# A change to a kernel

A Trainium2 kernel in Tile. Each change is traced through the code before it is run; then its result is given, and at the end why.

## The reference

~~~python
import jax, jax.numpy as jnp
from jax import lax
import numpy as np
D_MODEL = 2048
BATCH = 1
SEQ = 256
DEPTH = 1
CHUNK = 64
HEAD_DIM = 128
N_HEADS_SB = 8
N_HEADS_CA = 8
W_SB = N_HEADS_SB * HEAD_DIM
W_CA = N_HEADS_CA * HEAD_DIM
LEFT_CHUNKS = 8
BAND = (LEFT_CHUNKS + 1) * CHUNK
REL_CLIP = 128
N_REL = REL_CLIP + CHUNK
Q_BLOCK = 128
D_FF = -(-8 * D_MODEL // (3 * 256)) * 256
D_PLE = 256
EPS = 1e-6
NEG = -1e30
IN_COLS = 3 * W_SB + 3 * W_CA + 2 * D_MODEL
kernel_name = "hybrid_stickbreak_chunkrel_block"
def rmsnorm(x, g):
    xf = x.astype(jnp.float32)
    y = xf * lax.rsqrt(jnp.mean(xf * xf, axis=-1, keepdims=True) + EPS)
    return (y * g.astype(jnp.float32)).astype(x.dtype)
def stick_breaking_attention(q, k, v):
    B, S, H, Dh = q.shape
    scale = Dh ** -0.5
    outs = []
    for qb in range(S // Q_BLOCK):
        t0 = qb * Q_BLOCK
        t1 = t0 + Q_BLOCK
        kb = k[:, :t1]
        vb = v[:, :t1]
        z = jnp.einsum('bqhd,bkhd->bhqk', q[:, t0:t1], kb).astype(jnp.float32) * scale
        past = jnp.arange(t1)[None, :] < jnp.arange(t0, t1)[:, None]
        log_keep = jnp.where(past, jax.nn.log_sigmoid(-z), 0.0)
        between = lax.cumsum(log_keep, axis=3, reverse=True) - log_keep
        a = jnp.where(past, jnp.exp(jax.nn.log_sigmoid(z) + between), 0.0)
        outs.append(jnp.einsum('bhqk,bkhd->bqhd', a.astype(v.dtype), vb))
    return jnp.concatenate(outs, axis=1)
def chunked_relpos_attention(q, k, v, rel_bias):
    B, S, H, Dh = q.shape
    nc = S // CHUNK
    pad = LEFT_CHUNKS * CHUNK
    scale = Dh ** -0.5
    kp = jnp.pad(k, ((0, 0), (pad, 0), (0, 0), (0, 0)))
    vp = jnp.pad(v, ((0, 0), (pad, 0), (0, 0), (0, 0)))
    qc = jnp.moveaxis(q.reshape(B, nc, CHUNK, H, Dh), 1, 0)
    s_loc = jnp.arange(BAND)[None, :]
    rel = s_loc - (jnp.arange(CHUNK)[:, None] + pad)
    rel_idx = jnp.clip(rel, -REL_CLIP, CHUNK - 1) + REL_CLIP
    bias = rel_bias.astype(jnp.float32)[:, rel_idx]
    def one_chunk(args):
        c, qblk = args
        start = c * CHUNK
        kb = lax.dynamic_slice_in_dim(kp, start, BAND, axis=1)
        vb = lax.dynamic_slice_in_dim(vp, start, BAND, axis=1)
        valid = (start + s_loc) >= pad
        z = jnp.einsum('bqhd,bkhd->bhqk', qblk, kb).astype(jnp.float32) * scale + bias
        w = jax.nn.softmax(jnp.where(valid, z, NEG), axis=-1)
        return jnp.einsum('bhqk,bkhd->bqhd', w.astype(v.dtype), vb)
    out = lax.map(one_chunk, (jnp.arange(nc), qc))
    return jnp.moveaxis(out, 0, 1).reshape(B, S, H, Dh)
def setup_inputs(seed: int = 0) -> dict:
    key = jax.random.key(seed)
    ks = jax.random.split(key, 16)
    f32 = jnp.float32
    def w(k, shape, fan_in):
        return jax.random.normal(k, shape, f32) * fan_in ** -0.5
    def gain(k, shape):
        return 1.0 + 0.05 * jax.random.normal(k, shape, f32)
    return {
        "x": jax.random.normal(ks[0], (BATCH, SEQ, D_MODEL), f32),
        "p": jax.random.normal(ks[1], (DEPTH, BATCH, SEQ, D_PLE), f32),
        "w_in": w(ks[2], (DEPTH, D_MODEL, IN_COLS), D_MODEL),
        "w_sb_out": w(ks[3], (DEPTH, W_SB, D_MODEL), W_SB),
        "w_ca_out": w(ks[4], (DEPTH, W_CA, D_MODEL), W_CA),
        "w_mix_out": w(ks[5], (DEPTH, D_MODEL, D_MODEL), D_MODEL),
        "rel_bias": 0.3 * jax.random.normal(ks[6], (DEPTH, N_HEADS_CA, N_REL), f32),
        "g_mix": gain(ks[7], (DEPTH, D_MODEL)),
        "g_ffn": gain(ks[8], (DEPTH, D_MODEL)),
        "g_ple": gain(ks[9], (DEPTH, D_MODEL)),
        "g_final": gain(ks[10], (D_MODEL,)),
        "w_ffn_in": w(ks[11], (DEPTH, D_MODEL, 2 * D_FF), D_MODEL),
        "w_ffn_out": w(ks[12], (DEPTH, D_FF, D_MODEL), D_FF),
        "w_ple_in": w(ks[13], (DEPTH, D_PLE, D_MODEL), D_PLE),
        "w_ple_gate": w(ks[14], (DEPTH, D_MODEL, D_MODEL), D_MODEL),
    }
def reference(x, p, w_in, w_sb_out, w_ca_out, w_mix_out, rel_bias, g_mix, g_ffn, g_ple, g_final,
              w_ffn_in, w_ffn_out, w_ple_in, w_ple_gate):
    B, S, _ = x.shape
    splits = [W_SB, 2 * W_SB, 3 * W_SB, 3 * W_SB + W_CA, 3 * W_SB + 2 * W_CA, 3 * W_SB + 3 * W_CA,
              3 * W_SB + 3 * W_CA + D_MODEL]
    for i in range(DEPTH):
        h = rmsnorm(x, g_mix[i])
        proj = h @ w_in[i]
        q_sb, k_sb, v_sb, q_ca, k_ca, v_ca, gate_sb, gate_ca = jnp.split(proj, splits, axis=-1)
        y_sb = stick_breaking_attention(q_sb.reshape(B, S, N_HEADS_SB, HEAD_DIM),
                                        k_sb.reshape(B, S, N_HEADS_SB, HEAD_DIM),
                                        v_sb.reshape(B, S, N_HEADS_SB, HEAD_DIM)).reshape(B, S, W_SB)
        y_ca = chunked_relpos_attention(q_ca.reshape(B, S, N_HEADS_CA, HEAD_DIM),
                                        k_ca.reshape(B, S, N_HEADS_CA, HEAD_DIM),
                                        v_ca.reshape(B, S, N_HEADS_CA, HEAD_DIM),
                                        rel_bias[i]).reshape(B, S, W_CA)
        merged = (jax.nn.sigmoid(gate_sb) * (y_sb @ w_sb_out[i])
                  + jax.nn.sigmoid(gate_ca) * (y_ca @ w_ca_out[i]))
        x = x + merged @ w_mix_out[i]
        h = rmsnorm(x, g_ffn[i])
        g_ff, u_ff = jnp.split(h @ w_ffn_in[i], 2, axis=-1)
        x = x + (jax.nn.silu(g_ff) * u_ff) @ w_ffn_out[i]
        h = rmsnorm(x, g_ple[i])
        x = x + jax.nn.sigmoid(h @ w_ple_gate[i]) * (p[i] @ w_ple_in[i])
    return rmsnorm(x, g_final)
_drawn_inputs = setup_inputs
def setup_inputs(seed=0):
    import zlib
    import numpy as np
    out = dict(_drawn_inputs(seed))
    spreads = {}
    factors = {'g_ple': 7.021}
    for name, (base, spread) in spreads.items():
        noise = np.random.default_rng([zlib.crc32(name.encode()), seed]).standard_normal(out[name].shape)
        drawn = base * np.exp(spread * noise) if base else spread * noise
        out[name] = __import__('jax').numpy.asarray(drawn.astype(out[name].dtype))
    for name, factor in factors.items():
        out[name] = (out[name] * factor).astype(out[name].dtype)
    return out
~~~

## The kernel

This version passes the check below.

~~~python
from collections import deque
from contextlib import ExitStack
import concourse.bass as bass
import concourse.tile as tile
from concourse import mybir
from concourse.masks import make_identity
from concourse._compat import with_exitstack
F32 = mybir.dt.float32
F32R = mybir.dt.float32r
AF = mybir.ActivationFunctionType
ALU = mybir.AluOpType
AX = mybir.AxisListType
PSUM = bass.MemoryType.PSUM
P = 128
S = 256
NT = 2
D = 2048
KD = D // P
HEADS = 8
W = HEADS * P
D_FF = 5632
D_PLE = 256
CHUNK = 64
REL_CLIP = 128
N_REL = REL_CLIP + CHUNK
EPS = 1e-6
NEG = -1e30
SCALE = P**-0.5
NB = 512
FB = 256
FF_BLOCKS = [16, 16, 12]
LOAD_AHEAD = 4
SPLIT_AHEAD = 2
@with_exitstack
def block_kernel(ctx: ExitStack, tc: tile.TileContext, x, p, w_in, w_sb_out, w_ca_out, w_mix_out,
                 rel_bias, g_mix, g_ffn, g_ple, g_final, w_ffn_in, w_ffn_out, w_ple_in, w_ple_gate,
                 out):
    nc = tc.nc
    dma_w = nc.sync
    dma_x = nc.gpsimd
    xr = x[0].rearrange("(t p) d -> p t d", p=P)
    outr = out[0].rearrange("(t p) d -> p t d", p=P)
    cp = ctx.enter_context(tc.tile_pool(name="const", bufs=1))
    wp = ctx.enter_context(tc.tile_pool(name="wts", bufs=1))
    dp = ctx.enter_context(tc.tile_pool(name="dram", bufs=1, space=bass.MemoryType.DRAM))
    ps_mm = ctx.enter_context(tc.tile_pool(name="ps_mm", bufs=4, space=PSUM))
    ps_ax = ctx.enter_context(tc.tile_pool(name="ps_ax", bufs=2, space=PSUM))
    def aux(name):
        return ps_ax.tile([P, 1024], F32, tag="ax", name=name)
    nc.scalar.preload_act_table_set("natural_log_exp_and_others")
    def const(name, shape, dt=F32):
        return cp.tile(shape, dt, tag=name, name=name)
    T1 = const("T1", [P, KD, 2, S], F32R)
    T2 = const("T2", [P, KD, 2, S], F32R)
    xT = const("xT", [P, KD, S])
    ident = const("ident", [P, P])
    make_identity(nc, ident)
    ones = const("ones", [P, P])
    nc.gpsimd.memset(ones, 1.0)
    mhalf = const("mhalf", [P, NT])
    nc.gpsimd.memset(mhalf, -0.5)
    pin_d = dp.tile([P, NT, D], F32, tag="pin_d", name="pin_d")
    ext_d = dp.tile([HEADS, P, 384], F32, tag="ext_d", name="ext_d")
    gT = const("gT", [P, 48])
    rbc = const("rbc", [P, S])
    rstd = {n: const(f"rstd_{n}", [P, NT]) for n in ("mix", "ffn", "ple")}
    sqs = const("sqs", [P, 2, S])
    def square_sum(kt, sq):
        if kt == 0:
            nc.gpsimd.tensor_copy(sqs, sq)
        else:
            nc.gpsimd.tensor_tensor(sqs, sqs, sq, ALU.add)
    def norm(n):
        ps = aux("nps")
        for t in range(NT):
            for k in range(2):
                nc.tensor.matmul(ps[:, t : t + 1], sqs[:, k, t * P : (t + 1) * P], ones[:, 0:1],
                                 start=k == 0, stop=k == 1)
        ms = const(f"ms_{n}", [P, NT])
        nc.vector.tensor_scalar(ms, ps[:, :NT], 1.0 / D, EPS, ALU.mult, ALU.add)
        nc.gpsimd.tensor_tensor(rstd[n], ms, mhalf, ALU.pow)
    def broadcast_rstd(n, pool):
        dg = pool.tile([P, S], F32, tag="dg", name="dg")
        for t in range(NT):
            nc.vector.tensor_scalar(dg[:, t * P : (t + 1) * P], ident, rstd[n][:, t : t + 1], None, ALU.mult)
        ps = aux("rps")
        nc.tensor.matmul(ps[:, :S], ones, dg, start=True, stop=True)
        nc.vector.tensor_copy(rbc, ps[:, :S])
    pieces = []
    tasks = deque()
    done = set()
    def run_task():
        name, fn = tasks.popleft()
        fn()
        if name is not None:
            done.add(name)
    def group(kind, wsrc, n0, kts, lhs, post, needs=lambda kt: None, row0=0, keep=None):
        ncol, nk = (NB, 2) if kind == "row" else (FB, 4)
        g = dict(kind=kind, post=post, lhs=lhs, ps=None, keep=keep)
        kts = list(kts)
        for j in range(0, len(kts), nk):
            part = kts[j : j + nk]
            r = (row0 + j) * P
            pieces.append(dict(
                g=g, kts=part, ncol=ncol, first=j == 0, last=j + nk >= len(kts),
                src=wsrc[r : r + len(part) * P, n0 : n0 + ncol].rearrange("(k p) n -> p k n", p=P),
                needs=[k for k in (needs(kt) for kt in part) if k is not None],
            ))
    def load(pc):
        if state["loaded"] < KD // 2:
            xs = slice(state["loaded"] * 2 * P, (state["loaded"] + 1) * 2 * P)
            dma_w.dma_start(xt[:, :, xs], xr[:, :, xs])
        raw = wp.tile([P, 1024], F32, tag="raw", name="raw", bufs=4)
        pc["raw"] = raw
        n = len(pc["kts"]) * pc["ncol"]
        dma_w.dma_start(raw[:, :n].rearrange("p (k n) -> p k n", n=pc["ncol"]), pc["src"])
    def split(pc):
        for k in pc["needs"]:
            while k not in done:
                run_task()
        n = len(pc["kts"]) * pc["ncol"]
        raw = pc.pop("raw")[:, :n]
        if pc["g"]["keep"] is None:
            hi = wp.tile([P, 1024], F32R, tag="hi", name="hi", bufs=3)[:, :n]
            lo = wp.tile([P, 1024], F32R, tag="lo", name="lo", bufs=3)[:, :n]
        else:
            hi, lo = (t[:, pc["kts"][0] * pc["ncol"] :][:, :n] for t in pc["g"]["keep"])
        m = n // 2 if pc is pieces[0] else n
        for c in range(0, n, m):
            nc.scalar.copy(hi[:, c : c + m], raw[:, c : c + m])
            nc.vector.tensor_tensor(lo[:, c : c + m], raw[:, c : c + m], hi.bitcast(F32)[:, c : c + m], ALU.subtract)
        pc["hi"] = hi.rearrange("p (k n) -> p k n", n=pc["ncol"])
        pc["lo"] = lo.rearrange("p (k n) -> p k n", n=pc["ncol"])
    def row_products(ps, lhs, kt, t, hi, lo, a, z):
        xh = lhs[:, kt, 0, t * P : (t + 1) * P]
        xl = lhs[:, kt, 1, t * P : (t + 1) * P]
        nc.tensor.matmul(ps, xh, hi, start=a, stop=False)
        nc.tensor.matmul(ps, xh, lo, start=False, stop=False)
        nc.tensor.matmul(ps, xl, hi, start=False, stop=z)
    def products(pc):
        g = pc["g"]
        if pc["first"]:
            g["ps"] = [ps_mm.tile([P, 512], F32, tag="mm", name=f"mm{t}") for t in range(2)]
        hi, lo, lhs = pc["hi"], pc["lo"], g["lhs"]
        for i, kt in enumerate(pc["kts"]):
            a, z = pc["first"] and i == 0, pc["last"] and i == len(pc["kts"]) - 1
            for t in range(1 if g["keep"] is not None else 2):
                ps = g["ps"][t]
                if g["kind"] == "row":
                    row_products(ps, lhs, kt, t, hi[:, i, :], lo[:, i, :], a, z)
                else:
                    f = slice(t * P, (t + 1) * P)
                    nc.tensor.matmul(ps, hi[:, i, f], lhs[:, kt, :, :].rearrange("p c s -> p (c s)"),
                                     start=a, stop=False)
                    nc.tensor.matmul(ps[:, :S], lo[:, i, f], lhs[:, kt, 0, :], start=False, stop=z)
        del pc["hi"], pc["lo"]
        if pc["last"]:
            g["post"](g["ps"])
            g["ps"] = None
    state = dict(loaded=0, split=0, at=0)
    def prefetch():
        while state["loaded"] < min(len(pieces), state["at"] + LOAD_AHEAD + 1):
            load(pieces[state["loaded"]])
            state["loaded"] += 1
        ahead = 1 if state["at"] < KD // 2 else SPLIT_AHEAD
        while state["split"] < min(len(pieces), state["at"] + ahead + 1):
            split(pieces[state["split"]])
            state["split"] += 1
    def flush(every=1):
        while state["at"] < len(pieces):
            pc = pieces[state["at"]]
            prefetch()
            products(pc)
            state["at"] += 1
            if tasks and state["at"] % every == 0:
                run_task()
    def halves(ps, pool):
        tm = pool.tile([P, S], F32, tag="tm", name="tm", bufs=2)
        nc.scalar.copy(tm, ps[:, S:])
        sm = pool.tile([P, S], F32, tag="sm", name="sm", bufs=2)
        nc.vector.tensor_tensor(sm, ps[:, :S], tm, ALU.add)
        return sm
    def put_split(dst, kt, src):
        nc.scalar.copy(dst[:, kt, 0, :], src)
        nc.vector.tensor_tensor(dst[:, kt, 1, :], src, dst.bitcast(F32)[:, kt, 0, :], ALU.subtract)
    def put_split_gain(dst, kt, src, gain):
        g = gT[:, gain + kt : gain + kt + 1]
        nc.scalar.activation(dst[:, kt, 0, :], src, AF.Identity, scale=g)
        nc.vector.scalar_tensor_tensor(dst[:, kt, 1, :], src, g, dst.bitcast(F32)[:, kt, 0, :],
                                       ALU.mult, ALU.subtract)
    mid_stack = ExitStack()
    mp = mid_stack.enter_context(tc.tile_pool(name="mid", bufs=2))
    start = ExitStack()
    sp = start.enter_context(tc.tile_pool(name="start", bufs=1))
    gm = sp.tile([KD, P], F32, tag="gm", name="gm")
    dma_w.dma_start(gm, g_mix[0].rearrange("(k p) -> k p", p=P))
    xt = sp.tile([P, NT, D], F32, tag="xt", name="xt")
    pt = sp.tile([P, NT, D_PLE], F32, tag="pt", name="pt")
    dma_x.dma_start(pt, p[0, 0].rearrange("(t p) d -> p t d", p=P))
    gr = sp.tile([2 * KD, P], F32, tag="gr", name="gr")
    for j, gv in enumerate((g_ffn, g_ple)):
        dma_x.dma_start(gr[KD * j : KD * j + KD, :], gv[0].rearrange("(k p) -> k p", p=P))
    pT = sp.tile([P, 2, 2, S], F32R, tag="pT", name="pT")
    def gains(src, c0, n):
        ps = aux("gps")
        nc.tensor.transpose(ps[:, :n], src, ident[:n, :n])
        nc.vector.tensor_copy(gT[:, c0 : c0 + n], ps[:, :n])
    def x_pair(kt):
        ps = aux("xps")[:, :512].rearrange("p (k s) -> p k s", k=2)
        for k in range(2):
            for t in range(NT):
                nc.tensor.transpose(ps[:, k, t * P : (t + 1) * P], xt[:, t, (kt + k) * P : (kt + k + 1) * P], ident)
        g = [gT[:, kt + k : kt + k + 1] for k in range(2)]
        nc.scalar.activation(T1[:, kt, 0, :], ps[:, 0, :], AF.Identity, scale=g[0])
        nc.vector.tensor_scalar(T1[:, kt + 1, 0, :], ps[:, 1, :], g[1], None, ALU.mult)
        for k in range(2):
            nc.vector.scalar_tensor_tensor(T1[:, kt + k, 1, :], ps[:, k, :], g[k], T1.bitcast(F32)[:, kt + k, 0, :],
                                           ALU.mult, ALU.subtract)
            done.add(("hmix", kt + k))
        xk = xT[:, kt : kt + 2, :]
        nc.scalar.copy(xk, ps)
        sq = sp.tile([P, 2, S], F32, tag="sq", name="sq", bufs=2)
        nc.gpsimd.tensor_tensor(sq, xk, xk, ALU.mult)
        square_sum(kt, sq)
    def p_transposes():
        ps = aux("pps")[:, :512].rearrange("p (k s) -> p k s", k=2)
        for k in range(2):
            for t in range(NT):
                nc.tensor.transpose(ps[:, k, t * P : (t + 1) * P], pt[:, t, k * P : (k + 1) * P], ident)
        nc.scalar.copy(pT[:, :, 0, :], ps)
        nc.vector.tensor_tensor(pT[:, :, 1, :], ps, pT.bitcast(F32)[:, :, 0, :], ALU.subtract)
    def mix_norm():
        norm("mix")
        broadcast_rstd("mix", sp)
    gains(gm, 0, KD)
    for kt in range(0, KD, 2):
        tasks.append((None, lambda kt=kt: x_pair(kt)))
    tasks.append(("p", p_transposes))
    tasks.append((None, lambda: None))
    tasks.append((None, mix_norm))
    w2 = w_in[0]
    hneed = lambda kt: ("hmix", kt)
    def v_tile():
        return mp.tile([P, NT, NB], F32, tag="v", name="v")
    def scale_v(v, ps):
        for t in range(NT):
            nc.scalar.activation(v[:, t, :], ps[t], AF.Identity, scale=rstd["mix"][:, t : t + 1])
    def pin_post(c):
        def post(ps):
            if c == 0:
                while "v" not in done:
                    run_task()
            st = sp.tile([P, NT, NB], F32, tag="pst", name="pst", bufs=2)
            for t in range(NT):
                nc.scalar.copy(st[:, t, :], ps[t])
            dma_x.dma_start(pin_d[:, :, c * NB : (c + 1) * NB], st)
        return post
    v0 = v_tile()
    group("row", w2, 2 * W, range(KD), T1, lambda ps: tasks.append(("v", lambda: scale_v(v0, ps))), needs=hneed)
    for c in range(4):
        group("row", w_ple_in[0], c * NB, range(2), pT, pin_post(c), needs=lambda kt: "p")
    flush()
    gains(gr, KD, 2 * KD)
    ext = sp.tile([HEADS, 384], F32, tag="ext", name="ext")
    rb = sp.tile([HEADS, N_REL], F32, tag="rb", name="rb")
    dma_x.dma_start(rb, rel_bias[0])
    nc.gpsimd.memset(ext, 0.0)
    nc.gpsimd.tensor_copy(ext[:, 127 : 127 + N_REL], rb)
    nc.gpsimd.tensor_scalar(ext[:, 0:127], ext[:, 0:127], rb[:, 0:1], None, ALU.add)
    nc.gpsimd.tensor_scalar(ext[:, 127 + N_REL :], ext[:, 127 + N_REL :], rb[:, N_REL - 1 :], None, ALU.add)
    dma_x.dma_start(ext_d, ext.unsqueeze(1).to_broadcast((HEADS, P, 384)))
    while tasks:
        run_task()
    start.close()
    att = ExitStack()
    ap = att.enter_context(tc.tile_pool(name="att", bufs=2))
    onesr = ap.tile([P, P], F32R, tag="onesr", name="onesr", bufs=1)
    nc.gpsimd.tensor_copy(onesr, ones)
    below = ap.tile([P, P], F32R, tag="below", name="below", bufs=1)
    tri = ap.tile([P, P], F32, tag="e", name="tri", bufs=1)
    nc.gpsimd.affine_select(out=tri, in_=ones, compare_op=ALU.is_gt, fill=0.0, base=0,
                            pattern=[[-1, P]], channel_multiplier=1)
    nc.gpsimd.tensor_copy(below, tri)
    past = ap.tile([P, P], F32, tag="past", name="past", bufs=1)
    nc.gpsimd.affine_select(out=past, in_=ones, compare_op=ALU.is_gt, fill=0.0, base=0,
                            pattern=[[1, P]], channel_multiplier=-1)
    def strictly_past(a):
        v = a[:, :512].rearrange("p (b s) -> p b s", s=P)
        nc.vector.tensor_tensor(v, v, past.unsqueeze(1).to_broadcast((P, 4, P)), ALU.mult)
    gates = ap.tile([P, 2, KD, S], F32, tag="gates", name="gates", bufs=1)
    def feat_post(dst, h0, sc, then):
        def post(ps):
            for f in range(2):
                sm = halves(ps[f], mp)
                if sc is None:
                    nc.vector.tensor_tensor(dst[:, h0 + f, :], sm, rbc, ALU.mult)
                else:
                    nc.vector.scalar_tensor_tensor(dst[:, h0 + f, :], sm, sc, rbc, ALU.mult, ALU.mult)
            if then is not None:
                then()
        return post
    def split_y(ps, kt):
        src = ps[:, :512].rearrange("p (k s) -> p k s", k=2)
        nc.scalar.copy(T2[:, kt : kt + 2, 0, :], src)
        nc.vector.tensor_tensor(T2[:, kt : kt + 2, 1, :], src, T2.bitcast(F32)[:, kt : kt + 2, 0, :], ALU.subtract)
        done.add(("y", kt))
        done.add(("y", kt + 1))
    def weighted_values(v, h, kt, blocks):
        yp = aux("yp")
        for j in range(2):
            hs = slice((h + j) * P, (h + j + 1) * P)
            b00, b01, b11 = blocks(j)
            o = j * S
            nc.tensor.matmul(yp[:, o : o + P], v[:, 0, hs], b00, start=True, stop=True)
            nc.tensor.matmul(yp[:, o + P : o + S], v[:, 0, hs], b01, start=True, stop=False)
            nc.tensor.matmul(yp[:, o + P : o + S], v[:, 1, hs], b11, start=False, stop=True)
        split_y(yp, kt)
    def sb_tasks(qT, kT, v, h0):
        st = {}
        N = 6 * P
        def s1(h):
            zt = aux("zp")
            for j in range(2):
                q, k = qT[:, h + j, :], kT[:, h + j, :]
                for blk, ks, qs in ((j, 0, 0), (2 + j, P, P), (4 + j, 0, P)):
                    nc.tensor.matmul(zt[:, blk * P : (blk + 1) * P], k[:, ks : ks + P], q[:, qs : qs + P],
                                     start=True, stop=True)
            z = zt[:, :N]
            e = ap.tile([P, N], F32, tag="e", name="e", bufs=1)
            nc.scalar.activation(e, z, AF.Abs)
            nc.scalar.activation(e, e, AF.Exp, scale=-1.0)
            nc.scalar.activation(e, e, AF.Ln, bias=1.0)
            ls = ap.tile([P, N], F32, tag="ls", name="ls", bufs=1)
            nc.vector.scalar_tensor_tensor(ls, z, 0.0, e, ALU.min, ALU.subtract)
            nc.vector.scalar_tensor_tensor(e, z, 0.0, e, ALU.max, ALU.add)
            strictly_past(e)
            sh = ap.tile([P, N], F32R, tag="sh", name="sh", bufs=1)
            sl = ap.tile([P, N], F32R, tag="sl", name="sl", bufs=1)
            nc.scalar.copy(sh, e)
            nc.vector.tensor_tensor(sl, e, sh.bitcast(F32), ALU.subtract)
            st[h] = ls, sh, sl
        def s2(h):
            ls, sh, sl = st[h]
            bt = aux("bt")
            nc.tensor.matmul(bt[:, 0:512], below, sh[:, 0:512], start=True, stop=False)
            nc.tensor.matmul(bt[:, 0:512], below, sl[:, 0:512], start=False, stop=True)
            nc.tensor.matmul(bt[:, 512:N], below, sh[:, 512:N], start=True, stop=False)
            nc.tensor.matmul(bt[:, 512:N], below, sl[:, 512:N], start=False, stop=False)
            nc.tensor.matmul(bt[:, 512:N], onesr, sh[:, 256:512], start=False, stop=False)
            nc.tensor.matmul(bt[:, 512:N], onesr, sl[:, 256:512], start=False, stop=True)
            nc.vector.tensor_tensor(ls, ls, bt[:, :N], ALU.subtract)
            nc.scalar.activation(ls, ls, AF.Exp)
            strictly_past(ls)
            st[h] = ls
        def s3(h):
            a = st.pop(h)
            weighted_values(v, h, h0 + h, lambda j: [a[:, b * P : (b + 1) * P] for b in (j, 4 + j, 2 + j)])
        return s1, s2, s3
    def ca_tasks(qT, kT, v, h0):
        st = {}
        parts = ((1, slice(0, 256)), (0, slice(256, 384)))
        def s1(h):
            bias = ap.tile([P, 2, 256], F32, tag="bias", name="bias")
            for j in range(2):
                src = ext_d[h0 + h + j]
                dma_x.dma_start(bias[:, j, :], bass.AP(tensor=src.tensor, offset=src.offset + 127,
                                                       ap=[[383, P], [1, 256]]))
            nc.gpsimd.memset(bias[0:CHUNK, :, 256 - CHUNK :], NEG)
            zt = aux("zp")
            for j in range(2):
                q, k = qT[:, h + j, :], kT[:, h + j, :]
                o = j * 512
                nc.tensor.matmul(zt[:, o : o + 256], q[:, P:], k, start=True, stop=True)
                nc.tensor.matmul(zt[:, o + 256 : o + 384], q[:, :P], k[:, :P], start=True, stop=True)
            z = zt.rearrange("p (j n) -> p j n", j=2)
            zs = ap.tile([P, 2, 384], F32, tag="ls", name="zs", bufs=1)
            mx = ap.tile([P, 2, 2], F32, tag="mx", name="mx")
            sm = ap.tile([P, 2, 2], F32, tag="sums", name="sums")
            for t, sl in parts:
                nc.vector.tensor_tensor(zs[:, :, sl], z[:, :, sl], bias[:, :, 0:256] if t else bias[:, :, 128:256], ALU.add)
                nc.vector.tensor_reduce(out=mx[:, t, :], in_=zs[:, :, sl], op=ALU.max, axis=AX.X, negate=True)
            for t, sl in parts:
                for j in range(2):
                    nc.scalar.activation(zs[:, j, sl], zs[:, j, sl], AF.Exp, bias=mx[:, t, j : j + 1],
                                         accum_out=sm[:, t, j : j + 1])
            nc.vector.reciprocal(sm, sm)
            for t, sl in parts:
                for j in range(2):
                    nc.vector.tensor_scalar(zs[:, j, sl], zs[:, j, sl], sm[:, t, j : j + 1], None, ALU.mult)
            st[h] = zs
        def s2(h):
            zs = st[h]
            tp = aux("wt")
            for j in range(2):
                for b in range(3):
                    nc.tensor.transpose(tp[:, j * 512 + b * P : j * 512 + (b + 1) * P], zs[:, j, b * P : (b + 1) * P], ident)
            a = ap.tile([P, 2, 384], F32, tag="e", name="a", bufs=1)
            nc.vector.tensor_copy(a, tp.rearrange("p (j n) -> p j n", j=2)[:, :, :384])
            st[h] = a
        def s3(h):
            a = st.pop(h)
            weighted_values(v, h, HEADS + h0 + h,
                            lambda j: [a[:, j, b * P : (b + 1) * P] for b in (2, 0, 1)])
        return s1, s2, s3
    def push_attention(s1, s2, s3):
        for s, h in ((s1, 0), (s2, 0), (s3, 0), (s1, 2), (s2, 2), (s3, 2)):
            tasks.append((None, lambda s=s, h=h: s(h)))
    for mixer, make in ((0, sb_tasks), (1, ca_tasks)):
        for b in range(2):
            c0 = mixer * 3 * W + b * NB
            qT = mp.tile([P, 4, S], F32, tag="qT", name="qT")
            kT = mp.tile([P, 4, S], F32, tag="kT", name="kT")
            first = mixer == 0 and b == 0
            v = v0 if first else v_tile()
            if not first:
                group("row", w2, c0 + 2 * W, range(KD), T1, lambda ps, v=v: scale_v(v, ps), needs=hneed)
            for dst, off, sc in ((qT, 0, SCALE), (kT, W, None)):
                for j in range(2):
                    then = None
                    if off and j == 1:
                        then = lambda t=make(qT, kT, v, 4 * b): push_attention(*t)
                    group("feat", w2, c0 + off + j * FB, range(KD), T1, feat_post(dst, 2 * j, sc, then), needs=hneed)
            flush(4)
    def gate_post(m, j):
        def post(ps):
            for f in range(2):
                sm = halves(ps[f], mp)
                nc.vector.tensor_tensor(gates[:, m, 2 * j + f, :], sm, rbc, ALU.mult)
        return post
    for j in range(8):
        for m in range(2):
            group("feat", w2, 6 * W + m * D + j * FB, range(KD), T1, gate_post(m, j), needs=hneed)
    flush(4)
    def out_post(m, j):
        def post(ps):
            gt = gates[:, m, 2 * j : 2 * j + 2, :]
            nc.scalar.activation(gt, gt, AF.Sigmoid)
            for f in range(2):
                kt = 2 * j + f
                sm = halves(ps[f], mp)
                nc.vector.tensor_tensor(gates[:, m, kt, :], sm, gates[:, m, kt, :], ALU.mult)
            if m == 1:
                for kt in (2 * j, 2 * j + 1):
                    mg = gates[:, 0, kt, :]
                    nc.gpsimd.tensor_tensor(mg, mg, gates[:, 1, kt, :], ALU.add)
                    put_split(T1, kt, mg)
        return post
    for j in range(8):
        for m, wo in ((0, w_sb_out), (1, w_ca_out)):
            group("feat", wo[0], j * FB, range(8 * m, 8 * m + 8), T2, out_post(m, j),
                  needs=lambda kt: ("y", kt))
    flush(4)
    while tasks:
        run_task()
    att.close()
    mid_stack.close()
    lp = ctx.enter_context(tc.tile_pool(name="late", bufs=1))
    T3 = lp.tile([P, KD, 2, S], F32R, tag="T3", name="T3")
    x2 = lp.tile([P, NT, D], F32, tag="x2", name="x2")
    gf = lp.tile([P, D], F32, tag="gf", name="gf")
    dma_x.dma_start(gf, g_final.rearrange("(o d) -> o d", o=1).to_broadcast((P, D)))
    def norm_task(n):
        norm(n)
        if n == "ffn":
            tasks.append((None, lambda: broadcast_rstd(n, lp)))
    def residual_post(j, dst, gain, norm_of):
        def post(ps):
            for f in range(2):
                kt = 2 * j + f
                xk = xT[:, kt, :]
                nc.vector.tensor_tensor(xk, ps[f][:, :S], xk, ALU.add)
                nc.vector.tensor_tensor(xk, ps[f][:, S:], xk, ALU.add)
                if dst is not None:
                    put_split_gain(dst, kt, xk, gain)
            if dst is not None:
                sq = lp.tile([P, 2, S], F32, tag="tg", name="sq", bufs=2)
                nc.scalar.activation(sq, xT[:, 2 * j : 2 * j + 2, :], AF.Square)
                square_sum(2 * j, sq)
                if j == 7:
                    tasks.append((None, lambda: None))
                    tasks.append((None, lambda: norm_task(norm_of)))
        return post
    for j in range(8):
        group("feat", w_mix_out[0], j * FB, range(KD), T1, residual_post(j, T3, 16, "ffn"))
    flush()
    hold = {}
    def g_post(j):
        def post(ps):
            tg = lp.tile([P, 2, S], F32, tag="tg", name="tg", bufs=2)
            sg = lp.tile([P, 2, S], F32, tag="sg", name="sg", bufs=2)
            for f in range(2):
                sm = halves(ps[f], lp)
                nc.vector.tensor_tensor(tg[:, f, :], sm, rbc, ALU.mult)
            nc.scalar.activation(sg, tg, AF.Sigmoid)
            nc.gpsimd.tensor_tensor(tg, tg, sg, ALU.mult)
            hold[j] = tg
        return post
    def u_post(j, dst, kt0):
        def post(ps):
            tg = hold.pop(j)
            for f in range(2):
                sm = halves(ps[f], lp)
                nc.vector.tensor_tensor(sm, sm, rbc, ALU.mult)
                nc.vector.tensor_tensor(sm, sm, tg[:, f, :], ALU.mult)
                put_split(dst, kt0 + f, sm)
        return post
    k0 = 0
    for blk, nk in enumerate(FF_BLOCKS):
        dst = (T2, T1, T2)[blk]
        for i in range(0, nk, 2):
            j = (k0 + i) // 2
            group("feat", w_ffn_in[0], j * FB, range(KD), T3, g_post(j))
            group("feat", w_ffn_in[0], D_FF + j * FB, range(KD), T3, u_post(j, dst, i))
        last = blk == len(FF_BLOCKS) - 1
        for j in range(8):
            group("feat", w_ffn_out[0], j * FB, range(nk), dst,
                  residual_post(j, T1 if last else None, 32, "ple"), row0=k0)
        k0 += nk
    flush()
    pins = {}
    def x2_chunk(c):
        def fn():
            pi = pins[c] = lp.tile([P, NT, NB], F32, tag="pi", name="pi", bufs=2)
            dma_x.dma_start(pi, pin_d[:, :, c * NB : (c + 1) * NB])
            ps = aux("x2p")
            for t in range(NT):
                for k in range(4):
                    nc.tensor.transpose(ps[:, t * NB + k * P : t * NB + (k + 1) * P],
                                        xT[:, 4 * c + k, t * P : (t + 1) * P], ident)
            nc.scalar.copy(x2[:, :, c * NB : (c + 1) * NB], ps.rearrange("p (t n) -> p t n", t=2))
        return fn
    msq = const("msq", [P, NT, 5])
    rest = const("rest", [P, NT])
    rfin = const("rfin", [P, NT])
    def gated(ps, t, c0, n, q):
        cs = slice(c0, c0 + n)
        pi = pins[c0 // NB][:, t, c0 % NB : c0 % NB + n]
        xc = x2[:, t, cs]
        sg = lp.tile([P, NB], F32, tag="sg", name="sgr", bufs=2)[:, :n]
        nc.scalar.activation(sg, ps, AF.Sigmoid, scale=rstd["ple"][:, t : t + 1])
        nc.vector.tensor_tensor(sg, sg, pi, ALU.mult)
        nc.vector.tensor_tensor(xc, xc, sg, ALU.add)
        jk = lp.tile([P, NB], F32, tag="tg", name="jk", bufs=2)[:, :n]
        nc.vector.scalar_tensor_tensor(jk, xc, 1.0 / D, xc, ALU.mult, ALU.mult,
                                       accum_out=msq[:, t, q : q + 1])
    def with_gain(t, c0, n):
        xc = x2[:, t, c0 : c0 + n]
        nc.vector.tensor_tensor(xc, xc, gf[:, c0 : c0 + n], ALU.mult)
    def sum_rest(t, q):
        nc.vector.tensor_reduce(out=rest[:, t : t + 1], in_=msq[:, t, :q], op=ALU.add, axis=AX.X)
        nc.vector.tensor_scalar(rest[:, t : t + 1], rest[:, t : t + 1], EPS, None, ALU.add)
    def finish(t, q, n):
        r = rfin[:, t : t + 1]
        ms = rest[:, t : t + 1]
        nc.vector.tensor_tensor(ms, ms, msq[:, t, q : q + 1], ALU.add)
        nc.gpsimd.tensor_tensor(r, ms, mhalf[:, t : t + 1], ALU.pow)
        with_gain(t, D - n, n)
        for c in (0, 2, 1, 3):
            xc = x2[:, t, c * NB : (c + 1) * NB]
            if c == 2:
                nc.scalar.activation(xc, xc, AF.Identity, scale=r)
            else:
                nc.vector.tensor_scalar(xc, xc, r, None, ALU.mult)
            dma_w.dma_start(outr[:, t, c * NB : (c + 1) * NB], xc)
    def ple_post(c):
        def post(ps):
            for t in range(NT):
                gated(ps[t], t, c * NB, NB, c)
                with_gain(t, c * NB, NB)
        return post
    keep = [t.rearrange("p k c s -> p (k c s)") for t in (T2, T3)]
    def last_post(ps):
        sum_rest(0, 3)
        gated(ps[0], 0, 3 * NB, NB, 3)
        finish(0, 3, NB)
        hi, lo = (k.rearrange("p (k n) -> p k n", n=NB) for k in keep)
        for u in range(2):
            cs = slice(u * FB, (u + 1) * FB)
            po = ps[1] if u == 0 else ps_mm.tile([P, 512], F32, tag="mm", name="mml")
            for kt in range(KD):
                row_products(po[:, :FB], T1, kt, 1, hi[:, kt, cs], lo[:, kt, cs], kt == 0, kt == KD - 1)
            gated(po[:, :FB], 1, 3 * NB + u * FB, FB, 3 + u)
            if u == 0:
                with_gain(1, 3 * NB, FB)
                sum_rest(1, 4)
        finish(1, 4, FB)
    for c in range(4):
        tasks.append((None, x2_chunk(c)))
    for c in range(3):
        group("row", w_ple_gate[0], c * NB, range(KD), T1, ple_post(c))
    group("row", w_ple_gate[0], 3 * NB, range(KD), T1, last_post, keep=keep)
    flush()
_INS = ['x', 'p', 'w_in', 'w_sb_out', 'w_ca_out', 'w_mix_out', 'rel_bias', 'g_mix', 'g_ffn', 'g_ple',
        'g_final', 'w_ffn_in', 'w_ffn_out', 'w_ple_in', 'w_ple_gate']
def kernel(**inputs):
    import numpy as np
    import concourse.bacc as bacc
    from concourse.bass_utils import run_bass_kernel_spmd
    nc = bacc.Bacc("TRN2", target_bir_lowering=False, num_devices=1)
    arrays, args = {}, []
    for name in _INS:
        a = np.ascontiguousarray(inputs[name])
        arrays[f"in_{name}"] = a
        args.append(nc.dram_tensor(f"in_{name}", a.shape, mybir.dt.from_np(a.dtype), kind="ExternalInput").ap())
    args.append(nc.dram_tensor("out_0", (1, S, D), F32, kind="ExternalOutput").ap())
    with tile.TileContext(nc, schedule_with_timeline_sim=True) as tc:
        block_kernel(tc, *args)
    r = run_bass_kernel_spmd(nc, [arrays], core_ids=[0])
    return r.results[0]["out_0"]
~~~

## The check

Each version is built for the chip and then run in the instruction-level simulator with its race detector on. The run must end, and the outputs must be finite and agree with the reference within bounds. A version can fail by a data race, a semaphore race, a deadlock, NaN or inf, wrong values, a read of memory that it has not written, or a refusal by the build. The simulator fills memory that was never written with NaN and refuses most reads of bytes that still belong to an earlier tile. Tile gives a tile its slot at its first write; tiles of one tag take their slots in the order in which the code first writes them, while other ready work may be reordered; a deadlock over slots is found when the kernel is built.

## Change 1, to the kernel above

~~~diff
--- before.py
+++ after.py
@@ -44,9 +44,9 @@
     wp = ctx.enter_context(tc.tile_pool(name="wts", bufs=1))
     dp = ctx.enter_context(tc.tile_pool(name="dram", bufs=1, space=bass.MemoryType.DRAM))
     ps_mm = ctx.enter_context(tc.tile_pool(name="ps_mm", bufs=4, space=PSUM))
-    ps_ax = ctx.enter_context(tc.tile_pool(name="ps_ax", bufs=2, space=PSUM))
+    ps_ax = []
     def aux(name):
-        return ps_ax.tile([P, 1024], F32, tag="ax", name=name)
+        return ps_ax[-1][0].tile([P, ps_ax[-1][1]], F32, tag="ax", name=name)
     nc.scalar.preload_act_table_set("natural_log_exp_and_others")
     def const(name, shape, dt=F32):
         return cp.tile(shape, dt, tag=name, name=name)
@@ -78,7 +78,7 @@
                                  start=k == 0, stop=k == 1)
         ms = const(f"ms_{n}", [P, NT])
         nc.vector.tensor_scalar(ms, ps[:, :NT], 1.0 / D, EPS, ALU.mult, ALU.add)
-        nc.gpsimd.tensor_tensor(rstd[n], ms, mhalf, ALU.pow)
+        return nc.gpsimd.tensor_tensor(rstd[n], ms, mhalf, ALU.pow)
     def broadcast_rstd(n, pool):
         dg = pool.tile([P, S], F32, tag="dg", name="dg")
         for t in range(NT):
@@ -106,14 +106,25 @@
                 src=wsrc[r : r + len(part) * P, n0 : n0 + ncol].rearrange("(k p) n -> p k n", p=P),
                 needs=[k for k in (needs(kt) for kt in part) if k is not None],
             ))
+    def load_x(kt, n):
+        cs = slice(kt * P, (kt + n) * P)
+        dma_w.dma_start(xt[:, :, cs], xr[:, :, cs])
     def load(pc):
-        if state["loaded"] < KD // 2:
-            xs = slice(state["loaded"] * 2 * P, (state["loaded"] + 1) * 2 * P)
-            dma_w.dma_start(xt[:, :, xs], xr[:, :, xs])
         raw = wp.tile([P, 1024], F32, tag="raw", name="raw", bufs=4)
         pc["raw"] = raw
         n = len(pc["kts"]) * pc["ncol"]
-        dma_w.dma_start(raw[:, :n].rearrange("p (k n) -> p k n", n=pc["ncol"]), pc["src"])
+        dst = raw[:, :n].rearrange("p (k n) -> p k n", n=pc["ncol"])
+        at = state["loaded"]
+        if at == 0:
+            for k in range(2):
+                load_x(k, 1)
+                if k == 0:
+                    dma_w.dma_start(gm, g_mix[0].rearrange("(k p) -> k p", p=P))
+                dma_w.dma_start(dst[:, k, :], pc["src"][:, k, :])
+            return
+        if at < KD // 2:
+            load_x(2 * at, 2)
+        dma_w.dma_start(dst, pc["src"])
     def split(pc):
         for k in pc["needs"]:
             while k not in done:
@@ -191,9 +202,9 @@
     mid_stack = ExitStack()
     mp = mid_stack.enter_context(tc.tile_pool(name="mid", bufs=2))
     start = ExitStack()
+    ps_ax.append((start.enter_context(tc.tile_pool(name="ps_st", bufs=4, space=PSUM)), 512))
     sp = start.enter_context(tc.tile_pool(name="start", bufs=1))
     gm = sp.tile([KD, P], F32, tag="gm", name="gm")
-    dma_w.dma_start(gm, g_mix[0].rearrange("(k p) -> k p", p=P))
     xt = sp.tile([P, NT, D], F32, tag="xt", name="xt")
     pt = sp.tile([P, NT, D_PLE], F32, tag="pt", name="pt")
     dma_x.dma_start(pt, p[0, 0].rearrange("(t p) d -> p t d", p=P))
@@ -205,20 +216,29 @@
         ps = aux("gps")
         nc.tensor.transpose(ps[:, :n], src, ident[:n, :n])
         nc.vector.tensor_copy(gT[:, c0 : c0 + n], ps[:, :n])
-    def x_pair(kt):
-        ps = aux("xps")[:, :512].rearrange("p (k s) -> p k s", k=2)
-        for k in range(2):
+    def x_tiles(kt, ps):
+        n = ps.shape[1]
+        for k in range(n):
             for t in range(NT):
                 nc.tensor.transpose(ps[:, k, t * P : (t + 1) * P], xt[:, t, (kt + k) * P : (kt + k + 1) * P], ident)
-        g = [gT[:, kt + k : kt + k + 1] for k in range(2)]
-        nc.scalar.activation(T1[:, kt, 0, :], ps[:, 0, :], AF.Identity, scale=g[0])
-        nc.vector.tensor_scalar(T1[:, kt + 1, 0, :], ps[:, 1, :], g[1], None, ALU.mult)
-        for k in range(2):
-            nc.vector.scalar_tensor_tensor(T1[:, kt + k, 1, :], ps[:, k, :], g[k], T1.bitcast(F32)[:, kt + k, 0, :],
+        for k in range(n):
+            g = gT[:, kt + k : kt + k + 1]
+            hi = T1[:, kt + k, 0, :]
+            if k == 0:
+                nc.scalar.activation(hi, ps[:, k, :], AF.Identity, scale=g)
+            else:
+                nc.vector.tensor_scalar(hi, ps[:, k, :], g, None, ALU.mult)
+            nc.vector.scalar_tensor_tensor(T1[:, kt + k, 1, :], ps[:, k, :], g, hi.bitcast(F32),
                                            ALU.mult, ALU.subtract)
             done.add(("hmix", kt + k))
+        nc.scalar.copy(xT[:, kt : kt + n, :], ps)
+    def x_pair(kt):
+        if kt == 0:
+            for k in range(2):
+                x_tiles(k, ps_mm.tile([P, 512], F32, tag="mm", name="xps")[:, :S].unsqueeze(1))
+        else:
+            x_tiles(kt, aux("xps").rearrange("p (k n) -> p k n", k=2))
         xk = xT[:, kt : kt + 2, :]
-        nc.scalar.copy(xk, ps)
         sq = sp.tile([P, 2, S], F32, tag="sq", name="sq", bufs=2)
         nc.gpsimd.tensor_tensor(sq, xk, xk, ALU.mult)
         square_sum(kt, sq)
@@ -229,8 +249,9 @@
                 nc.tensor.transpose(ps[:, k, t * P : (t + 1) * P], pt[:, t, k * P : (k + 1) * P], ident)
         nc.scalar.copy(pT[:, :, 0, :], ps)
         nc.vector.tensor_tensor(pT[:, :, 1, :], ps, pT.bitcast(F32)[:, :, 0, :], ALU.subtract)
+    started = {}
     def mix_norm():
-        norm("mix")
+        started["norm"] = norm("mix")
         broadcast_rstd("mix", sp)
     gains(gm, 0, KD)
     for kt in range(0, KD, 2):
@@ -261,17 +282,10 @@
         group("row", w_ple_in[0], c * NB, range(2), pT, pin_post(c), needs=lambda kt: "p")
     flush()
     gains(gr, KD, 2 * KD)
-    ext = sp.tile([HEADS, 384], F32, tag="ext", name="ext")
-    rb = sp.tile([HEADS, N_REL], F32, tag="rb", name="rb")
-    dma_x.dma_start(rb, rel_bias[0])
-    nc.gpsimd.memset(ext, 0.0)
-    nc.gpsimd.tensor_copy(ext[:, 127 : 127 + N_REL], rb)
-    nc.gpsimd.tensor_scalar(ext[:, 0:127], ext[:, 0:127], rb[:, 0:1], None, ALU.add)
-    nc.gpsimd.tensor_scalar(ext[:, 127 + N_REL :], ext[:, 127 + N_REL :], rb[:, N_REL - 1 :], None, ALU.add)
-    dma_x.dma_start(ext_d, ext.unsqueeze(1).to_broadcast((HEADS, P, 384)))
     while tasks:
         run_task()
     start.close()
+    ps_ax.append((ctx.enter_context(tc.tile_pool(name="ps_ax", bufs=2, space=PSUM)), 1024))
     att = ExitStack()
     ap = att.enter_context(tc.tile_pool(name="att", bufs=2))
     onesr = ap.tile([P, P], F32R, tag="onesr", name="onesr", bufs=1)
@@ -285,8 +299,18 @@
     nc.gpsimd.affine_select(out=past, in_=ones, compare_op=ALU.is_gt, fill=0.0, base=0,
                             pattern=[[1, P]], channel_multiplier=-1)
     def strictly_past(a):
-        v = a[:, :512].rearrange("p (b s) -> p b s", s=P)
-        nc.vector.tensor_tensor(v, v, past.unsqueeze(1).to_broadcast((P, 4, P)), ALU.mult)
+        for v in (a[:, :512].rearrange("p (b t s) -> p b t s", b=2, t=2)[:, :, 0, :],
+                  a[:, 512:].rearrange("p (b s) -> p b s", b=2)):
+            nc.vector.tensor_tensor(v, v, past.unsqueeze(1).to_broadcast((P, 2, P)), ALU.mult)
+    ext = ap.tile([HEADS, 384], F32, tag="ls", name="ext", bufs=1)
+    rb = ap.tile([HEADS, N_REL], F32, tag="rb", name="rb", bufs=1)
+    with tc.issue_after(started["norm"].ins):
+        dma_x.dma_start(rb, rel_bias[0])
+        nc.gpsimd.memset(ext, 0.0)
+        nc.gpsimd.tensor_copy(ext[:, 127 : 127 + N_REL], rb)
+        nc.gpsimd.tensor_scalar(ext[:, 0:127], ext[:, 0:127], rb[:, 0:1], None, ALU.add)
+        nc.gpsimd.tensor_scalar(ext[:, 127 + N_REL :], ext[:, 127 + N_REL :], rb[:, N_REL - 1 :], None, ALU.add)
+        dma_x.dma_start(ext_d, ext.unsqueeze(1).to_broadcast((HEADS, P, 384)))
     gates = ap.tile([P, 2, KD, S], F32, tag="gates", name="gates", bufs=1)
     def feat_post(dst, h0, sc, then):
         def post(ps):
@@ -305,26 +329,44 @@
         nc.vector.tensor_tensor(T2[:, kt : kt + 2, 1, :], src, T2.bitcast(F32)[:, kt : kt + 2, 0, :], ALU.subtract)
         done.add(("y", kt))
         done.add(("y", kt + 1))
-    def weighted_values(v, h, kt, blocks):
+    def split_of(*srcs):
+        sh = ap.tile([P, 6 * P], F32R, tag="sh", name="sh", bufs=1)
+        sl = ap.tile([P, 6 * P], F32R, tag="sl", name="sl", bufs=1)
+        c = 0
+        for src in srcs:
+            shape = list(src.shape[1:])
+            n = shape[0] * shape[1] if len(shape) == 2 else shape[0]
+            hi, lo = (t[:, c : c + n] for t in (sh, sl))
+            hf = hi.bitcast(F32)
+            if len(shape) == 2:
+                hi, lo, hf = (t.rearrange("p (a b) -> p a b", a=shape[0]) for t in (hi, lo, hf))
+            nc.scalar.copy(hi, src)
+            nc.vector.tensor_tensor(lo, src, hf, ALU.subtract)
+            c += n
+        return sh, sl
+    def three_products(ps, sh, sl, ws, xs, stop):
+        nc.tensor.matmul(ps, sh[:, ws], sh[:, xs], start=True, stop=False)
+        nc.tensor.matmul(ps, sh[:, ws], sl[:, xs], start=False, stop=False)
+        nc.tensor.matmul(ps, sl[:, ws], sh[:, xs], start=False, stop=stop)
+    def weighted_values(v, h, kt, a0, a1):
+        sh, sl = split_of(v[:, 0, h * P : (h + 2) * P], a0)
         yp = aux("yp")
         for j in range(2):
-            hs = slice((h + j) * P, (h + j + 1) * P)
-            b00, b01, b11 = blocks(j)
             o = j * S
-            nc.tensor.matmul(yp[:, o : o + P], v[:, 0, hs], b00, start=True, stop=True)
-            nc.tensor.matmul(yp[:, o + P : o + S], v[:, 0, hs], b01, start=True, stop=False)
-            nc.tensor.matmul(yp[:, o + P : o + S], v[:, 1, hs], b11, start=False, stop=True)
+            three_products(yp[:, o : o + S], sh, sl, slice(j * P, (j + 1) * P), slice((j + 1) * S, (j + 2) * S), False)
+            nc.tensor.matmul(yp[:, o + P : o + S], v[:, 1, (h + j) * P : (h + j + 1) * P], a1(j), start=False, stop=True)
         split_y(yp, kt)
     def sb_tasks(qT, kT, v, h0):
         st = {}
         N = 6 * P
         def s1(h):
+            sh, sl = split_of(kT[:, h : h + 2, :P], qT[:, h : h + 2, :])
             zt = aux("zp")
             for j in range(2):
-                q, k = qT[:, h + j, :], kT[:, h + j, :]
-                for blk, ks, qs in ((j, 0, 0), (2 + j, P, P), (4 + j, 0, P)):
-                    nc.tensor.matmul(zt[:, blk * P : (blk + 1) * P], k[:, ks : ks + P], q[:, qs : qs + P],
-                                     start=True, stop=True)
+                three_products(zt[:, j * S : (j + 1) * S], sh, sl, slice(j * P, (j + 1) * P),
+                               slice((j + 1) * S, (j + 2) * S), True)
+                nc.tensor.matmul(zt[:, 512 + j * P : 512 + (j + 1) * P], kT[:, h + j, P:], qT[:, h + j, P:],
+                                 start=True, stop=True)
             z = zt[:, :N]
             e = ap.tile([P, N], F32, tag="e", name="e", bufs=1)
             nc.scalar.activation(e, z, AF.Abs)
@@ -334,27 +376,24 @@
             nc.vector.scalar_tensor_tensor(ls, z, 0.0, e, ALU.min, ALU.subtract)
             nc.vector.scalar_tensor_tensor(e, z, 0.0, e, ALU.max, ALU.add)
             strictly_past(e)
-            sh = ap.tile([P, N], F32R, tag="sh", name="sh", bufs=1)
-            sl = ap.tile([P, N], F32R, tag="sl", name="sl", bufs=1)
-            nc.scalar.copy(sh, e)
-            nc.vector.tensor_tensor(sl, e, sh.bitcast(F32), ALU.subtract)
-            st[h] = ls, sh, sl
+            st[h] = ls, *split_of(e)
         def s2(h):
             ls, sh, sl = st[h]
             bt = aux("bt")
-            nc.tensor.matmul(bt[:, 0:512], below, sh[:, 0:512], start=True, stop=False)
-            nc.tensor.matmul(bt[:, 0:512], below, sl[:, 0:512], start=False, stop=True)
-            nc.tensor.matmul(bt[:, 512:N], below, sh[:, 512:N], start=True, stop=False)
-            nc.tensor.matmul(bt[:, 512:N], below, sl[:, 512:N], start=False, stop=False)
-            nc.tensor.matmul(bt[:, 512:N], onesr, sh[:, 256:512], start=False, stop=False)
-            nc.tensor.matmul(bt[:, 512:N], onesr, sl[:, 256:512], start=False, stop=True)
+            later = bt[:, :512].rearrange("p (j t s) -> p j t s", j=2, t=2)[:, :, 1, :]
+            nc.tensor.matmul(bt[:, :512], below, sh[:, :512], start=True, stop=False)
+            nc.tensor.matmul(bt[:, :512], below, sl[:, :512], start=False, stop=False)
+            nc.tensor.matmul(later, onesr, sh[:, 512:], start=False, stop=False)
+            nc.tensor.matmul(later, onesr, sl[:, 512:], start=False, stop=True)
+            nc.tensor.matmul(bt[:, 512:N], below, sh[:, 512:], start=True, stop=False)
+            nc.tensor.matmul(bt[:, 512:N], below, sl[:, 512:], start=False, stop=True)
             nc.vector.tensor_tensor(ls, ls, bt[:, :N], ALU.subtract)
             nc.scalar.activation(ls, ls, AF.Exp)
             strictly_past(ls)
             st[h] = ls
         def s3(h):
             a = st.pop(h)
-            weighted_values(v, h, h0 + h, lambda j: [a[:, b * P : (b + 1) * P] for b in (j, 4 + j, 2 + j)])
+            weighted_values(v, h, h0 + h, a[:, :512], lambda j: a[:, 512 + j * P : 512 + (j + 1) * P])
         return s1, s2, s3
     def ca_tasks(qT, kT, v, h0):
         st = {}
@@ -366,11 +405,12 @@
                 dma_x.dma_start(bias[:, j, :], bass.AP(tensor=src.tensor, offset=src.offset + 127,
                                                        ap=[[383, P], [1, 256]]))
             nc.gpsimd.memset(bias[0:CHUNK, :, 256 - CHUNK :], NEG)
+            sh, sl = split_of(qT[:, h : h + 2, P:], kT[:, h : h + 2, :])
             zt = aux("zp")
             for j in range(2):
                 q, k = qT[:, h + j, :], kT[:, h + j, :]
                 o = j * 512
-                nc.tensor.matmul(zt[:, o : o + 256], q[:, P:], k, start=True, stop=True)
+                three_products(zt[:, o : o + S], sh, sl, slice(j * P, (j + 1) * P), slice((j + 1) * S, (j + 2) * S), True)
                 nc.tensor.matmul(zt[:, o + 256 : o + 384], q[:, :P], k[:, :P], start=True, stop=True)
             z = zt.rearrange("p (j n) -> p j n", j=2)
             zs = ap.tile([P, 2, 384], F32, tag="ls", name="zs", bufs=1)
@@ -392,15 +432,14 @@
             zs = st[h]
             tp = aux("wt")
             for j in range(2):
-                for b in range(3):
-                    nc.tensor.transpose(tp[:, j * 512 + b * P : j * 512 + (b + 1) * P], zs[:, j, b * P : (b + 1) * P], ident)
-            a = ap.tile([P, 2, 384], F32, tag="e", name="a", bufs=1)
-            nc.vector.tensor_copy(a, tp.rearrange("p (j n) -> p j n", j=2)[:, :, :384])
+                for b, o in ((2, j * S), (0, j * S + P), (1, 512 + j * P)):
+                    nc.tensor.transpose(tp[:, o : o + P], zs[:, j, b * P : (b + 1) * P], ident)
+            a = ap.tile([P, 6 * P], F32, tag="e", name="a", bufs=1)
+            nc.vector.tensor_copy(a, tp[:, : 6 * P])
             st[h] = a
         def s3(h):
             a = st.pop(h)
-            weighted_values(v, h, HEADS + h0 + h,
-                            lambda j: [a[:, j, b * P : (b + 1) * P] for b in (2, 0, 1)])
+            weighted_values(v, h, HEADS + h0 + h, a[:, :512], lambda j: a[:, 512 + j * P : 512 + (j + 1) * P])
         return s1, s2, s3
     def push_attention(s1, s2, s3):
         for s, h in ((s1, 0), (s2, 0), (s3, 0), (s1, 2), (s2, 2), (s3, 2)):
~~~

### Trace

1. The diff, in order.
   - `ps_ax` becomes a list of (pool, width); `aux` takes the last entry, tag `ax`.
   - `norm` returns its last instruction.
   - `load` now issues the `gm` DMA inside its `at == 0` branch, and splits the first x and weight loads in two.
   - Pool `ps_st` (4 buffers of 512 F32) opens on `start`, and the early `dma_w.dma_start(gm, ...)` is deleted.
   - `x_pair` is cut into `x_tiles`, with `kt == 0` using `ps_mm`.
   - `mix_norm` stores an instruction in `started`.
   - The `ext`/`rb` block moves into pool `att`, under `issue_after`; `ps_ax` opens after `start.close()`.
   - `strictly_past` masks two views.
   - `split_of` and `three_products` feed the attention matmuls, and the column layouts change in `sb_tasks` and `ca_tasks`.

2. PSUM space. A tile of 512 F32 is 2048 bytes, one bank. `ps_mm` holds 4 banks and `ps_st` 4, which makes 8. After `start.close()` the new `ps_ax` needs 2 x 2 = 4 banks, again 8. The Trainium skill's PSUM page gives 8 banks per partition. In the start phase the `aux` users take 16 or 32 columns (`gps`), 512 (`xps`, `pps`), 2 (`nps`) and 256 (`rps`), all within 512. The space closes.

3. The moved `gm` load. Who writes `gm` before its first read? The tile is made by `gm = sp.tile([KD, P], F32, tag="gm", name="gm")`. The diff removes the DMA that followed it. The only remaining writer is in `load`, at `at == 0` and `k == 0`: `dma_w.dma_start(gm, g_mix[0].rearrange("(k p) -> k p", p=P))`.
   `load` is called only from `prefetch`, and `prefetch` only from `flush`. The reader is `gains(gm, 0, KD)`, which stands unchanged as context just after `mix_norm`. It is a direct call, not an entry in `tasks`, so it emits `nc.tensor.transpose(ps[:, :n], src, ident[:n, :n])` immediately.

4. Running that setup by hand.
   - `sp.tile` for gm, with no write.
   - The DMAs of `pt` and `gr`.
   - `gains(gm, 0, 16)`: a transpose of [16, 128] reads `gm`, and `tensor_copy` puts the result in `gT[:, 0:16]`.
   - Eight `x_pair` lambdas are queued, then `p`, an empty task and `mix_norm`.
   - `group` is called five times, and its body only appends to `pieces`.
   - `flush()` enters with `at` = 0; `prefetch` calls `load(pieces[0])`, which issues x tile 0 and then the `gm` DMA.
   So the read precedes the first write in traced order. Could dependency tracking turn the pair round? It follows access history, so the transpose has no earlier writer to wait for, and the later DMA becomes a write after a read. Nothing makes the transpose see g_mix. The tile has no slot at the read, since a slot comes at the first write. The finding is a read of memory that was never written, on every schedule.

5. Consequence in data. `gT[:, 0:16]` is the scale of every `T1` write in `x_tiles`, so unwritten bytes would reach `w_in`'s products if the read were let through.

6. `x_tiles`. `ps_mm.tile(...)[:, :S].unsqueeze(1)` is [128, 1, 256], so `n` = 1; the trip for kt = 2 gives [128, 2, 256], `n` = 2; the last, kt = 14, covers 14 and 15. For kt = 0 two `mm` slots are used before mm0 and mm1 of `v0`, four slots in all, and `split` runs the task before `products`. x bytes: piece 0 loads tiles 0 and 1, and piece i up to 7 loads 2i and 2i+1. The five-piece load-ahead comes before the splits, so x is written before it is read.

7. `issue_after`. Does `started["norm"]` exist when used? `while tasks: run_task()` stands before `start.close()`, so `mix_norm` has run. `ext` shares tag `ls`, with 384 columns in a slot sized for 768; the write to `ext_d` is traced before any `bias` read. It closes.

8. Layouts. `split_of` fills 256 + 512 = 768 columns in each two-source caller. In `sb_tasks`, head j has key block 0 against 256 queries at j*256, and key block 1 at 512 + j*128. The mask touches columns 0-127, 256-383 and 512-767, exactly the diagonal blocks. `later` picks columns 128-255 and 384-511 and adds the sums over key block 1. `ca_tasks` `s2` writes blocks 2, 0 at j*256 and 1 at 512 + j*128: queries 0-127 and 128-255 on keys 0-127, then keys 128-255. These agree with `a0` and `a1`.

9. Accumulation groups in `yp`. Head 0 covers columns 0-255 and head 1 columns 256-511 of one bank. Head 1's starting matmul clears that bank's bits by the Trainium skill's PSUM page, but head 0 has already taken its last matmul, `a1(0)`, in program order. No partial sum is lost. In `s2`, 0-511 and 512-767 lie in different banks.

10. Weighing. The tag sharing, banks and index maps hold. The one fault is certain and is met near the start: the transpose in `gains(gm, 0, KD)` reads `gm` before the DMA now buried in `load`. The forecast is failure by a read of unwritten memory; NaN would be the symptom only if that read were tolerated, and a refusal for the missing slot is the smaller alternative.

Verdict before the run: it reads memory that it has not written, or goes out of bounds (chance of passing: 4 in 100).

### Result

The version produced NaN or inf.

~~~text
NonfiniteError: gps_104 has 2048 nan elements, 100%
~~~

## Trying a fix

Steps 3 and 4 found this fault. The tile `gps` is what `gains(gm, 0, KD)` writes, and its 128 x 16 outputs are the 2048 NaN elements. A repair must trace that call after `load(pieces[0])` and before the first `x_tiles`; the head of `tasks` is such a place.

~~~diff
--- before.py
+++ after.py
@@ -254,5 +254,5 @@
         started["norm"] = norm("mix")
         broadcast_rstd("mix", sp)
-    gains(gm, 0, KD)
+    tasks.append((None, lambda: gains(gm, 0, KD)))
     for kt in range(0, KD, 2):
         tasks.append((None, lambda kt=kt: x_pair(kt)))
~~~

The first `prefetch` loads five pieces, so the `gm` DMA is traced before `split(pieces[0])` pops any task. That split needs `("hmix", 0)` and now runs `gains` first, then `x_pair(0)`. The queue is back at its old length after that. `gps` still fits one `ps_st` slot. Remaining risk lies in faults hidden later: the `issue_after` edge, the shared tags and the new accumulation groups, which steps 7 to 9 found sound. Chance of passing: 88 in 100.

The patched version passed the check.

The pass confirms that `gm` is now written before `gains` reads it; the patched version was not run on a chip. The patch cures the fault, adds no wait beyond the one on the `gm` DMA and keeps the whole change. "A repair must trace that call after `load(pieces[0])`" is too strict: the call may stay where it is if the `gm` DMA is issued just ahead of it, outside `load`.

## Why change 1 failed

The deciding rule is the check's own: memory that was never written holds NaN. A dependency follows traced order, so a DMA traced after the transpose cannot supply it. Before the change, `dma_w.dma_start(gm, ...)` stood right after `gm` was created and protected the read.

On a chip the code gives the transpose no loaded gain either: it would use whatever bytes lie there, and these scale every `T1` tile. Harm follows from the code; not run.

The trace in hindsight. Steps 3 and 4 decided the case and hold. Step 10 forecast a read of unwritten memory, with "NaN would be the symptom only if that read were tolerated". The result settles that doubt: the build accepted the kernel, the read went through, and NaN was the symptom. The refusal for a missing slot, which step 10 held as the smaller alternative, did not happen; step 4 took its remark about the slot from the check's text, and no refusal by the build followed from it here. The failing run left the `ext` block of step 7 and the attention layouts of steps 8 and 9 unjudged. The patched version retains them and passed.

To carry over. When a load is moved into a helper that runs later, find every read of its destination, in direct calls and in queued tasks, and check that the load is traced before the first of them.
